# A change to a kernel

A Trainium2 kernel in Tile. Each change is traced through the code before it is run; then its result is given, and at the end why.

## The inputs

From the reference program:

~~~python
D_MODEL = 1024
BATCH = 1
SEQ = 256
DEPTH = 1
GMLP_WIDTH = D_MODEL
GMLP_GROUPS = 4
GMLP_CHUNK = 128
N_HEADS = 8
HEAD_DIM = D_MODEL // N_HEADS
ATTN_WIDTH = N_HEADS * HEAD_DIM
MOBA_BLOCK = 256
MOBA_TOPK = 3
MOBA_QCHUNK = 16
N_EXPERTS = 32
TOP_K = 4
D_EXPERT = D_MODEL
SWIGLU_LIMIT = 7.0
SWIGLU_ALPHA = 1.702
MOE_BLOCK = 256
LN_EPS = 1e-5
DEEPNORM_ALPHA = (2 * DEPTH) ** 0.25
DEEPNORM_BETA = (8 * DEPTH) ** -0.25
IN_SPLITS = (GMLP_WIDTH, GMLP_WIDTH, ATTN_WIDTH, ATTN_WIDTH, ATTN_WIDTH, D_MODEL, D_MODEL)
IN_COLS = sum(IN_SPLITS)
kernel_name = "hybrid_gmlp_moba_moe_deepnorm"
_drawn_inputs = setup_inputs
def setup_inputs(seed: int = 0) -> dict:
    key = jax.random.key(seed)
    ks = jax.random.split(key, 24)
    f32 = jnp.float32
    def nrm(k, shape, scale):
        return jax.random.normal(k, shape, f32) * scale
    D, L, E, F = D_MODEL, DEPTH, N_EXPERTS, D_EXPERT
    C, G = GMLP_CHUNK, GMLP_GROUPS
    return {
        "x": nrm(ks[0], (BATCH, SEQ, D), 1.0),
        "ln_in_g": 1.0 + nrm(ks[1], (D,), 0.02),
        "ln_in_b": nrm(ks[2], (D,), 0.02),
        "w_in": nrm(ks[3], (L, D, IN_COLS), D ** -0.5),
        "gmlp_ln_g": 1.0 + nrm(ks[4], (L, GMLP_WIDTH), 0.02),
        "gmlp_ln_b": nrm(ks[5], (L, GMLP_WIDTH), 0.02),
        "w_spatial": nrm(ks[6], (L, G, C, C), C ** -0.5),
        "b_spatial": 1.0 + nrm(ks[7], (L, G, C), 0.02),
        "w_branch_a": nrm(ks[8], (L, GMLP_WIDTH, D), GMLP_WIDTH ** -0.5),
        "w_branch_b": nrm(ks[9], (L, ATTN_WIDTH, D), ATTN_WIDTH ** -0.5),
        "w_out": nrm(ks[10], (L, D, D), DEEPNORM_BETA * D ** -0.5),
        "ln_mix_g": 1.0 + nrm(ks[11], (L, D), 0.02),
        "ln_mix_b": nrm(ks[12], (L, D), 0.02),
        "w_router": nrm(ks[13], (L, D, E), D ** -0.5),
        "b_router": nrm(ks[14], (L, E), 0.01),
        "w_up": nrm(ks[15], (L, E, D, 2 * F), D ** -0.5),
        "b_up": nrm(ks[16], (L, E, 2 * F), 0.01),
        "w_down": nrm(ks[17], (L, E, F, D), DEEPNORM_BETA * F ** -0.5),
        "b_down": nrm(ks[18], (L, E, D), 0.01),
        "ln_ffn_g": 1.0 + nrm(ks[19], (L, D), 0.02),
        "ln_ffn_b": nrm(ks[20], (L, D), 0.02),
    }
def setup_inputs(seed=0):
    import zlib
    import numpy as np
    out = dict(_drawn_inputs(seed))
    spreads = {}
    factors = {'gmlp_ln_g': 74.075,
     'gmlp_ln_b': 79.767,
     'b_spatial': 58.538,
     'b_router': 3.477,
     'b_up': 8.0,
     'b_down': 8.0,
     'ln_ffn_g': 23.04,
     'ln_ffn_b': 23.807}
    for name, (base, spread) in spreads.items():
        noise = np.random.default_rng([zlib.crc32(name.encode()), seed]).standard_normal(out[name].shape)
        drawn = base * np.exp(spread * noise) if base else spread * noise
        out[name] = __import__('jax').numpy.asarray(drawn.astype(out[name].dtype))
    for name, factor in factors.items():
        out[name] = (out[name] * factor).astype(out[name].dtype)
    return out
~~~

## The kernel

This version passes the check below. Parts that the changes do not touch are left out, as marked.

~~~python
from contextlib import ExitStack
import concourse.bass as bass
import concourse.tile as tile
from concourse import mybir
from concourse._compat import with_exitstack
FT = mybir.dt.float32
FR = mybir.dt.float32r
BF = mybir.dt.bfloat16
I32 = mybir.dt.int32
U32 = mybir.dt.uint32
AF = mybir.ActivationFunctionType
OP = mybir.AluOpType
AX = mybir.AxisListType
PSUM = bass.MemoryType.PSUM
P = 128
D = 1024
T = 2
NC = 8
H = 8
HD = 128
G = 4
NE = 32
TOPK = 4
CAP = 64
POOL_U = (0, 1, 3)
MS = {mybir.EngineType.PE}
STARTS = {mybir.EngineType.PE, mybir.EngineType.DVE, mybir.EngineType.Activation}
GRP = 4
NOV = 16
WIDE = (8, 20)
NV = NE + len(WIDE)
NB = NV + NOV
EPS = 1e-5
LIMIT = 7.0
SW_ALPHA = 1.702
ALPHA = 2.0 ** 0.25
@with_exitstack
def tile_kernel(ctx: ExitStack, tc: tile.TileContext, x, ln_in_g, ln_in_b, w_in, gmlp_ln_g, gmlp_ln_b,
# ... lines 39 to 41 left out
    keep = ctx.enter_context(tc.tile_pool(name="keep", bufs=1))
    ringp = ctx.enter_context(tc.tile_pool(name="ring", bufs=1))
    small = ctx.enter_context(tc.tile_pool(name="small", bufs=2))
    s1 = ExitStack()
    bank = {"pool": s1.enter_context(tc.tile_pool(name="psum1", bufs=1, space=PSUM)), "mm": 4, "tp": 2, "at": 2}
    def ps_mm():
        return bank["pool"].tile([P, 512], FT, name="mm", bufs=bank["mm"])
    def ps_tp():
        return bank["pool"].tile([P, 512], FT, name="tp", bufs=bank["tp"])
    def ps_at():
        return bank["pool"].tile([P, 512], FT, name="at", bufs=bank["at"])
    def bcast(src, n):
        return bass.AP(tensor=src.tensor, offset=src.offset, ap=[[0, P], [1, n]])
    x_t = x[0].rearrange("(t p) d -> p t d", p=P)
    out_t = out[0].rearrange("(t p) d -> p t d", p=P)
    R = [ringp.tile([P, 8192], FT, name=f"R{i}") for i in range(4)]
    xn = keep.tile([P, T, D], FT, name="xn")
    acc = keep.tile([P, T, D], FT, name="acc")
    for t in range(T):
        nc.sync.dma_start(xn[:, t], x_t[:, t])
    ident = keep.tile([P, P], FT, name="ident")
    nc.vector.memset(ident, 1.0)
    nc.gpsimd.affine_select(ident, ident, pattern=[[-1, P]], compare_op=OP.is_equal, fill=0.0, base=0,
                            channel_multiplier=1)
    mhalf = keep.tile([P, 1], FT, name="mhalf")
    nc.vector.memset(mhalf, -0.5)
    lnrow = keep.tile([2 * NC, P], FT, name="lnrow")
    nc.scalar.dma_start(lnrow[:NC], ln_in_g.rearrange("(c p) -> c p", p=P))
    nc.scalar.dma_start(lnrow[NC:], ln_in_b.rearrange("(c p) -> c p", p=P))
    lm = keep.tile([P, 2, NC], FT, name="lm")
    wr = keep.tile([P, NC, NE], FT, name="wr")
    rb = keep.tile([P, NE], FT, name="rb")
    bup = keep.tile([P, 512], FT, name="bup")
    def sub(r, lo, shape):
        n = shape[0] * shape[1] if len(shape) == 2 else shape[0]
        v = R[r][:, lo:lo + n]
        if len(shape) == 2:
            v = v.rearrange("p (a b) -> p a b", a=shape[0])
        return v
# ... lines 81 to 104 left out
    n_pieces = 2 * len(mats)
    def load_piece(i):
        src = mats[i // 2][:, (i % 2) * 512:(i % 2) * 512 + 512].rearrange("(c p) n -> p c n", p=P)
        dst = piece_v[i % 3]
        if i == 0:
            for j in range(4):
                nc.sync.dma_start(dst[:, 2 * j:2 * j + 2], src[:, 2 * j:2 * j + 2])
        else:
            nc.sync.dma_start(dst, src)
    wu = w_up[0].rearrange("e (p c) n -> e p (c n)", c=NC)
    wd = w_down[0].rearrange("e (p c) n -> e p (c n)", c=NC)
    block_pos = [p for p in range(NE) for _ in range(2 if p in WIDE else 1)]
    blocks = [[v for v in range(NV) if block_pos[v] == p] for p in range(NE)]
# ... lines 118 to 127 left out
    frees = {i: u for i, u in enumerate(uses) if u not in uses[i + 1:]}
    ring = {}
    expert_at = {0: 0, 1: 1}
    dyn = {}
    def load_next(slot):
        if len(ring) == len(order):
            return
        p, k = order[len(ring)]
        ring[p, k] = slot
        dst = R[slot]
        if p not in expert_at:
            expert_at[p] = nc.values_load(dyn["ids"][0:1, block_pos.index(p):block_pos.index(p) + 1],
                                          engines=[mybir.EngineType.SP], min_val=0, max_val=NE - 1)
        e = expert_at[p]
        row = (wd if k == "d" else wu)
        row = row[e] if isinstance(e, int) else row[bass.ds(e, 1)].rearrange("o p n -> (o p) n")
        src = row if k == "d" else row[:, 0:8192] if k == "a" else row[:, 8192:16384]
        if len(ring) == len(order):
            for j in range(4):
                nc.sync.dma_start(dst[:, j * 2048:(j + 1) * 2048], src[:, j * 2048:(j + 1) * 2048])
        else:
            nc.sync.dma_start(dst, src)
    for i in range(3):
        load_piece(i)
    sp1 = s1.enter_context(tc.tile_pool(name="s1", bufs=1))
# ... lines 153 to 163 left out
    mask1 = sp1.tile([P, 256], FT, name="mask1")
    nc.gpsimd.memset(mask1, 0.0)
    nc.gpsimd.affine_select(mask1, mask1, pattern=[[-1, 256]], compare_op=OP.is_ge, fill=-3.0e38, base=128,
                            channel_multiplier=1)
    hTh = sp1.tile([P, NC, 256], FR, name="hTh")
    hTl = sp1.tile([P, NC, 256], FR, name="hTl")
    yTh = sp1.tile([P, NC, 256], FR, name="yTh")
    yTl = sp1.tile([P, NC, 256], FR, name="yTl")
    def ln_stats(src):
        st = small.tile([P, 2, 6], FT, name="st")
        for j in range(2):
            nc.vector.bn_stats(st[:, j], src[:, j * 512:(j + 1) * 512])
        mv = small.tile([P, 4], FT, name="mv")
        nc.vector.bn_aggr(mv[:, 0:2], st)
        nc.vector.tensor_scalar(mv[:, 2:3], mv[:, 1:2], EPS, None, op0=OP.add)
        nc.gpsimd.tensor_tensor(mv[:, 3:4], mv[:, 2:3], mhalf, op=OP.pow)
        def finish(dst):
            nc.vector.tensor_scalar(dst, src, mv[:, 0:1], mv[:, 3:4], op0=OP.subtract, op1=OP.mult)
        return finish
    def ln_norm(src, dst):
        ln_stats(src)(dst)
    def split_psum(ps, hi, lo):
        nc.scalar.activation(hi, ps, AF.Copy)
        nc.vector.tensor_tensor(lo, ps, hi.bitcast(FT), op=OP.subtract)
    lnc = sp1.tile([P, 2, NC], FT, name="lnc")
    def first_T(j):
        ps = ps_tp() if j < 2 else ps_at()
# ... lines 191 to 201 left out
        nc.vector.tensor_tensor(hTl[:, 2 * j:2 * j + 2], tmp[:, o:o + 2], hTh[:, 2 * j:2 * j + 2].bitcast(FT),
                                op=OP.subtract)
    nc.gpsimd.affine_select(ws_raw, ws_raw, pattern=[[0, G], [-1, P]], compare_op=OP.is_ge, fill=0.0, base=0,
                            channel_multiplier=1)
    bsT = sp1.tile([P, G], FT, name="bsT")
    def spatial_prep():
        ps = ps_tp()
        for g in range(G):
            nc.tensor.transpose(ps[:, g * P:(g + 1) * P], ws_raw[:, g], ident)
        nc.scalar.activation(wsT, ps.rearrange("p (g s) -> p g s", g=G), AF.Copy)
        ps = ps_tp()
        nc.tensor.transpose(ps[:, :G], bs_raw, ident[:G, :G])
        nc.vector.tensor_copy(bsT, ps[:, :G])
    def to_T(src, dh, dl, halves=(0, 1)):
        for hf in halves:
            for t in range(T):
                ps = ps_tp()
                for i in range(4):
                    c = 4 * hf + i
                    nc.tensor.transpose(ps[:, i * P:(i + 1) * P], src[:, t, c * P:(c + 1) * P], ident)
                v = ps.rearrange("p (c q) -> p c q", c=4)
                split_psum(v, dh[:, 4 * hf:4 * hf + 4, t * P:(t + 1) * P], dl[:, 4 * hf:4 * hf + 4, t * P:(t + 1) * P])
    def gmlp_norm():
        for t in range(T):
            ln_norm(va[:, t], va[:, t])
            nc.gpsimd.tensor_tensor(va[:, t], va[:, t], gmlp_gb[:, 0], op=OP.mult)
            nc.gpsimd.tensor_tensor(va[:, t], va[:, t], gmlp_gb[:, 1], op=OP.add)
    def spatial():
# ... lines 230 to 241 left out
        to_T(ua, yTh, yTl)
    def qk_T(src, dst, hf):
        for j in range(2):
            ps = ps_tp()
            for i in range(2):
                hd = 4 * hf + 2 * j + i
                for t in range(T):
                    o = i * 256 + t * P
                    nc.tensor.transpose(ps[:, o:o + P], src[:, t, hd * HD:(hd + 1) * HD], ident)
            hd = 4 * hf + 2 * j
            nc.scalar.activation(dst[:, hd:hd + 2], ps.rearrange("p (h q) -> p h q", h=2), AF.Copy)
    nmax = sp1.tile([P, 2, H], FT, name="nmax")
    ssum = sp1.tile([P, 2, H], FT, name="ssum")
    srec = sp1.tile([P, 2, H], FT, name="srec")
    SCALE = HD ** -0.5
# ... lines 257 to 305 left out
    def split(u):
        if u >= len(units):
            return
        i, j = units[u]
        w = piece_v[i % 3][:, 2 * j:2 * j + 2]
        hi = sp1.tile([P, 2, 512], FR, name="whi", bufs=3)
        lo = sp1.tile([P, 2, 512], FR, name="wlo", bufs=3)
        nc.scalar.activation(hi, w, AF.Copy)
        eng = nc.gpsimd if u in POOL_U else nc.vector
        eng.tensor_tensor(lo, w, hi.bitcast(FT), op=OP.subtract)
        wsplit[u] = (hi, lo)
    def evac(i, ps):
        nm, hf = names[i // 2], i % 2
        s = slice(hf * 512, hf * 512 + 512)
        for t in range(T):
            p = ps[t]
            if nm == "va":
                nc.scalar.activation(va[:, t, s], p, AF.Gelu)
            elif nm == "ua":
                nc.scalar.activation(ua[:, t, s], p, AF.Gelu)
            elif nm == "q":
                nc.scalar.activation(q_s[:, t, s], p, AF.Copy)
            elif nm == "k":
                nc.scalar.activation(k_s[:, t, s], p, AF.Copy)
            elif nm == "v":
                nc.scalar.activation(v_s[:, t, s], p, AF.Copy)
            elif nm == "ga":
                nc.scalar.activation(G1[:, t, s], p, AF.Sigmoid)
            elif nm == "gb":
                nc.scalar.activation(G2[:, t, s], p, AF.Sigmoid)
            elif nm == "A":
                nc.vector.tensor_tensor(G1[:, t, s], p, G1[:, t, s], op=OP.mult)
            elif nm == "B":
                nc.vector.tensor_tensor(G2[:, t, s], p, G2[:, t, s], op=OP.mult)
                nc.vector.tensor_tensor(G1[:, t, s], G1[:, t, s], G2[:, t, s], op=OP.add)
            else:
                nc.vector.scalar_tensor_tensor(acc[:, t, s], acc[:, t, s], ALPHA, p, op0=OP.mult, op1=OP.add)
    LOOK = 2
    def product(i, first=None):
        a_h, a_l = {"A": (yTh, yTl), "B": (yTh, yTl)}.get(names[i // 2], (hTh, hTl))
        ps = [ps_mm(), ps_mm()]
        for j in range(4):
            u = 4 * i + j
            split(u + LOOK)
            if first and 0 < j < 3:
                first(j + 1)
            hi, lo = wsplit.pop(u)
            todo = [(k, cc, t) for cc in range(2) for t in range(T) for k in range(3)]
            for k, cc, t in sorted(todo, key=lambda q: q[0]) if first else todo:
                c = 2 * j + cc
                nc.tensor.matmul(ps[t], (a_l if k == 1 else a_h)[:, c, t * P:(t + 1) * P], (lo if k == 2 else hi)[:, cc],
                                 start=c == 0 and k == 0, stop=c == NC - 1 and k == 2)
        return ps
    with tc.manual_schedule(engines=STARTS):
        ps = ps_at()
# ... lines 361 to 371 left out
    for i in range(n_pieces):
        nm, hf = names[i // 2], i % 2
        ps = product(i) if i else ps0
        if i:
            evac(i, ps)
        else:
            for t in range(T):
                nc.gpsimd.tensor_tensor(acc[:, t], xn[:, t], lnin_gb[:, 0], op=OP.mult)
                nc.gpsimd.tensor_tensor(acc[:, t], acc[:, t], lnin_gb[:, 1], op=OP.add)
            spatial_prep()
        if i + 3 < n_pieces:
            load_piece(i + 3)
        if nm == "va" and hf == 1:
            gmlp_norm()
        if nm == "q":
# ... lines 387 to 393 left out
        if nm == "A" and hf == 1:
            attend()
            load_next(2)
            load_next(3)
        if nm == "B":
            to_T(G1, hTh, hTl, (hf,))
    load_next(0)
    s1.close()
    bank.update(pool=ctx.enter_context(tc.tile_pool(name="psum2", bufs=1, space=PSUM, reuse_waits="tile")), mm=5, tp=1)
    sp2 = ctx.enter_context(tc.tile_pool(name="s2", bufs=1, reuse_waits="tile"))
    xT = [sp2.tile([P, NC, GRP * CAP], FT, name=f"xT{i}") for i in range(2)]
    AA = sp2.tile([P, 2048], FT, name="AA")
    hT2 = AA.rearrange("p (c q) -> p c q", c=NC)
    g_bc = xT[1][:, 0:4].rearrange("p c q -> p (c q)")
    bd = xT[1][:NE + 1, 4:8].rearrange("p c q -> p (c q)")
    nc.gpsimd.dma_start(g_bc, bcast(ln_mix_g[0], D))
    nc.gpsimd.dma_start(bd[:NE], b_down[0])
    nc.gpsimd.dma_start(bd[NE:NE + 1], ln_mix_b)
    iota_e = sp2.tile([P, NE], FT, name="iota_e")
    nc.gpsimd.iota(iota_e, pattern=[[1, NE]], base=0, channel_multiplier=0, allow_small_or_imprecise_dtypes=True)
    iota_s = sp2.tile([P, P], FT, name="iota_s")
    nc.gpsimd.iota(iota_s.rearrange("p (a s) -> p a s", a=2), pattern=[[0, 2], [1, CAP]], base=1, channel_multiplier=0, allow_small_or_imprecise_dtypes=True)
    ones = sp2.tile([P, P], BF, name="ones")
    nc.vector.memset(ones, 1.0)
    before = sp2.tile([P, P], BF, name="before")
    nc.gpsimd.affine_select(before, ones, pattern=[[1, P]], compare_op=OP.is_gt, fill=0.0, base=0,
                            channel_multiplier=-1)
    iota_p = sp2.tile([P, 1], FT, name="iota_p")
    nc.gpsimd.iota(iota_p, pattern=[[0, 1]], base=0, channel_multiplier=1, allow_small_or_imprecise_dtypes=True)
    iota_pn = sp2.tile([P, 4], FT, name="iota_pn")
    nc.gpsimd.iota(iota_pn, pattern=[[-1, 4]], base=0, channel_multiplier=1, allow_small_or_imprecise_dtypes=True)
    onesf = sp2.tile([NE, P], FT, name="onesf")
    nc.vector.memset(onesf, 1.0)
    pos_of = sp2.tile([NE, NB], FT, name="pos_of")
    off = sp2.tile([NE, NB], FT, name="off")
    nc.vector.memset(off[:, :NV], 0.0)
    seconds = [block_pos.index(w) + 1 for w in WIDE]
    for i, (lo, hi) in enumerate(zip([0] + seconds, seconds + [NV])):
        nc.gpsimd.iota(pos_of[:, lo:hi], pattern=[[1, hi - lo]], base=lo - i, channel_multiplier=0,
                       allow_small_or_imprecise_dtypes=True)
    for v in seconds:
        nc.vector.memset(off[:, v:v + 1], float(CAP))
    nc.gpsimd.iota(pos_of[:, NV:], pattern=[[1, NOV]], base=0, channel_multiplier=0, allow_small_or_imprecise_dtypes=True)
    ps = ps_at()
    for c in range(NC):
        nc.tensor.matmul(ps[:, :NE], lm[:, 1, c:c + 1].to_broadcast([P, P]), wr[:, c], start=c == 0, stop=c == NC - 1)
    nc.vector.tensor_tensor(rb, ps[:, :NE], rb, op=OP.add)
    wrg = wr
    nc.vector.tensor_tensor(wrg, wr, lm[:, 0, :, None].to_broadcast([P, NC, NE]), op=OP.mult)
    gates = sp2.tile([P, T, NE + 1], FT, name="gates")
    nc.vector.memset(gates[:, :, NE], ALPHA)
    maskb = sp2.tile([P, T, NE], BF, name="maskb")
    rk = sp2.tile([P, T, NE], FT, name="rk")
    zn = xn
    for t in range(T):
        zp = zn[:, t].rearrange("p (c q) -> p q c", c=NC)
        st = small.tile([P, 2, 6], FT, name="st")
        for j in range(2):
            nc.vector.bn_stats(st[:, j], acc[:, t, j * 512:(j + 1) * 512])
        mv = small.tile([P, 4], FT, name="mv")
        nc.vector.bn_aggr(mv[:, 0:2], st)
        nc.vector.tensor_scalar(mv[:, 2:3], mv[:, 1:2], EPS, None, op0=OP.add)
        nc.gpsimd.tensor_tensor(mv[:, 3:4], mv[:, 2:3], mhalf, op=OP.pow)
        nc.vector.tensor_scalar(zp, acc[:, t].rearrange("p (q c) -> p q c", c=NC), mv[:, 0:1], mv[:, 3:4],
                                op0=OP.subtract, op1=OP.mult)
        for j in range(2):
            ps = ps_tp()
            for i in range(4):
                c = 4 * j + i
                nc.tensor.transpose(ps[:, i * P:(i + 1) * P], zn[:, t, c * P:(c + 1) * P], ident)
            nc.scalar.activation(hT2[:, 4 * j:4 * j + 4, t * P:(t + 1) * P], ps.rearrange("p (c q) -> p c q", c=4),
                                 AF.Copy)
        ps = ps_at()
        for c in range(NC):
            nc.tensor.matmul(ps[:, :NE], hT2[:, c, t * P:(t + 1) * P], wrg[:, c], start=c == 0, stop=c == NC - 1)
        lg = sp2.tile([P, NE], FT, name="lg", bufs=2)
        nc.vector.tensor_tensor(lg, ps[:, :NE], rb, op=OP.add)
        v8 = sp2.tile([P, 8], FT, name="v8", bufs=2)
        nc.vector.max(v8, lg)
        i8 = sp2.tile([P, 8], U32, name="i8", bufs=2)
        nc.vector.max_index(i8, v8, lg)
        i4 = sp2.tile([P, TOPK], FT, name="i4", bufs=2)
        nc.vector.tensor_copy(i4, i8[:, :TOPK])
        eq = sp2.tile([P, NE, TOPK], FT, name="eq", bufs=1)
        nc.vector.tensor_tensor(eq, iota_e[:, :, None].to_broadcast([P, NE, TOPK]),
                                i4[:, None, :].to_broadcast([P, NE, TOPK]), op=OP.is_equal)
        mk = sp2.tile([P, NE], FT, name="mk", bufs=2)
        nc.vector.tensor_reduce(mk, eq, axis=AX.X, op=OP.add)
        nc.vector.tensor_copy(maskb[:, t], mk)
        ps = ps_at()
        nc.tensor.matmul(ps[:, :NE], before, maskb[:, t], start=True, stop=t == 0)
        if t:
            nc.tensor.matmul(ps[:, :NE], ones, maskb[:, 0], start=False, stop=True)
        nc.vector.scalar_tensor_tensor(rk[:, t], ps[:, :NE], 1.0, mk, op0=OP.add, op1=OP.mult)
        nv = sp2.tile([P, 4], FT, name="nv", bufs=2)
        nc.vector.tensor_scalar(nv[:, 0:1], v8[:, 0:1], -1.0, None, op0=OP.mult)
        ex = sp2.tile([P, NE], FT, name="ex", bufs=1)
        nc.scalar.activation(ex, lg, AF.Exp, bias=nv[:, 0:1])
        nc.vector.scalar_tensor_tensor(ex, ex, 1.0, mk, op0=OP.mult, op1=OP.mult, accum_out=nv[:, 1:2])
        nc.vector.reciprocal(nv[:, 2:3], nv[:, 1:2])
        nc.vector.tensor_scalar(gates[:, t, :NE], ex, nv[:, 2:3], None, op0=OP.mult)
    def one_hot(rank_cols, n):
        pt = sp2.tile([P, T, GRP, P], FT, name="pt", bufs=2)
        for t in range(T):
            nc.vector.tensor_tensor(pt[:, t, :n], iota_s[:, None, :].to_broadcast([P, n, P]),
                                    rank_cols(t)[:, :, None].to_broadcast([P, n, P]), op=OP.is_equal)
        return pt
    def gather(pt, dst, n):
        w = n * CAP
        for j in range(4):
            ps = ps_at()
            for i in range(2):
                c = 2 * j + i
                for t in range(T):
                    nc.tensor.matmul(ps[:, i * w:(i + 1) * w], zn[:, t, c * P:(c + 1) * P], pt[:, t, :n, :CAP],
                                     start=t == 0, stop=t == T - 1)
            for i in range(2):
                c = 2 * j + i
                if i:
                    nc.vector.tensor_scalar(dst[:, c, :w], ps[:, i * w:(i + 1) * w], lm[:, 0, c:c + 1],
                                            lm[:, 1, c:c + 1], op0=OP.mult, op1=OP.add)
                else:
                    nc.scalar.activation(dst[:, c, :w], ps[:, i * w:(i + 1) * w], AF.Identity,
                                         scale=lm[:, 0, c:c + 1], bias=lm[:, 1, c:c + 1])
    def scatter_T(pt, i):
        ps = ps_at()
        for t in range(T):
            nc.tensor.transpose(ps[:, t * P:(t + 1) * P], pt[:, t, i], ident)
        qt = sp2.tile([P, T, P], FR, name="qt", bufs=2)
        nc.vector.tensor_copy(qt, ps[:, :T * P].rearrange("p (t q) -> p t q", t=T))
        return qt
    def up_bias(ps, sel):
        for h in range(2):
            for j in range(2):
                nc.tensor.matmul(ps[h][j * CAP:(j + 1) * CAP], sel(2 * j + h), bup, start=True, stop=False)
    def up_mm(ps, w, xs, c0, last, hooks=None):
        v = w.rearrange("p (c n) -> p c n", c=4)
        order = [(h, c) for h in range(2) for c in range(4)] if last else [(h, c) for c in range(4) for h in range(2)]
        for n, (h, c) in enumerate(order):
            for j in range(2):
                nc.tensor.matmul(ps[h][j * CAP:(j + 1) * CAP], xs[:, c0 + c],
                                 v[:, c, j * D + h * 512:j * D + h * 512 + 512], start=False,
                                 stop=last and c == 3)
            for f in (hooks or {}).get(n, []):
                f()
    def swiglu(ps, act):
        av = act.rearrange("p (c q) -> p q c", c=NC)
        for h in range(2):
            gg = sp2.tile([CAP, 512], FT, name="gg", bufs=2)
            sg = sp2.tile([CAP, 512], FT, name="sg", bufs=2)
            uu = av[:, h * 64:(h + 1) * 64]
            nc.vector.tensor_scalar(gg, ps[h][:CAP], LIMIT, None, op0=OP.min)
            nc.scalar.activation(sg, gg, AF.Sigmoid, scale=SW_ALPHA)
            nc.vector.tensor_scalar(uu, ps[h][CAP:].rearrange("p (q c) -> p q c", c=NC), LIMIT, -LIMIT, op0=OP.min,
                                    op1=OP.max)
            nc.gpsimd.tensor_tensor(gg, gg, sg, op=OP.mult)
            nc.vector.scalar_tensor_tensor(uu, uu, 1.0, gg.rearrange("p (q c) -> p q c", c=NC), op0=OP.add, op1=OP.mult)
    def act_T(act):
        ps = ps_tp()
        for c in range(NC):
            nc.tensor.transpose(ps[:, c * CAP:(c + 1) * CAP], act[:, c * P:(c + 1) * P], ident[:CAP, :CAP])
        at = sp2.tile([P, NC, CAP], FT, name="actT", bufs=2)
        nc.vector.tensor_copy(at, ps.rearrange("p (c q) -> p c q", c=NC))
        return at
    def down(at, w):
        py = ps_mm()
        v = w.rearrange("p (c n) -> p c n", c=NC)
        for c in range(NC):
            for j in range(2):
                nc.tensor.matmul(py[j * CAP:(j + 1) * CAP], at[:, c], v[:, c, j * 512:(j + 1) * 512], start=c == 0,
                                 stop=c == NC - 1)
        y = sp2.tile([P, 2, 512], FR, name="y", bufs=1)
        for j in range(2):
            a, b = (slice(0, CAP), slice(CAP, P)) if j == 0 else (slice(CAP, P), slice(0, CAP))
            nc.scalar.activation(y[a, j], py[a], AF.Copy)
            nc.vector.tensor_tensor(y[b, j], py[a], y[a, j].bitcast(FT), op=OP.subtract)
        return y
    def combine(y, qt, gate, ts=range(T)):
        for t in ts:
            for j in range(2):
                ps = ps_at()
                nc.tensor.matmul(ps, qt[:, t], y[:, j], start=True, stop=True)
                a = acc[:, t, j * 512:(j + 1) * 512]
                nc.vector.scalar_tensor_tensor(a, ps, gate(t), a, op0=OP.mult, op1=OP.add)
    tab = sp2.tile([P, 2 * T + 1, NB], FT, name="tab")
    ids = sp2.tile([P, NB], I32, name="ids")
    left = sp2.tile([P, 1], I32, name="left")
    sel = sp2.tile([P, NV, 4], FT, name="sel")
# ... lines 582 to 585 left out
    cm = sp2.tile([P, 48], FT, name="cm")
    perm = sp2.tile([NE, NB], FT, name="perm")
    shift = sp2.tile([NE, NB], FT, name="shift")
    nw = len(WIDE)
    def place_counts():
        ps = ps_at()
        for t in range(T):
            nc.tensor.matmul(ps[:, :NE], ones, maskb[:, t], start=t == 0, stop=t == T - 1)
        for t in range(T):
            nc.tensor.matmul(ps[:NE, NE:NE + 1], maskb[:, t], ones[:, 0:1], start=t == 0, stop=t == T - 1)
        nc.vector.tensor_copy(cm[:, :NE], ps[:, :NE])
        nc.vector.tensor_copy(cm[:NE, 40:41], ps[:NE, NE:NE + 1])
        nc.vector.memset(cm[:, 0:2], -1.0)
        v8 = sp2.tile([P, 8], FT, name="v8", bufs=2)
        nc.vector.max(v8, cm[:, :NE])
        i8 = sp2.tile([P, 8], U32, name="i8", bufs=2)
        nc.vector.max_index(i8, v8, cm[:, :NE])
        nc.vector.tensor_copy(cm[:, 32:32 + nw], i8[:, :nw])
        nc.vector.tensor_scalar(cm[:NE, 34:34 + nw], cm[:NE, 32:32 + nw], iota_p[:NE], None, op0=OP.is_equal)
        nc.vector.tensor_reduce(cm[:NE, 36:37], cm[:NE, 34:34 + nw], axis=AX.X, op=OP.add)
        nb = sp2.tile([NE, 2], BF, name="nb")
        nc.vector.tensor_scalar(nb[:, 0:1], cm[:NE, 36:37], -1.0, 1.0, op0=OP.mult, op1=OP.add)
        c = cm[:NE]
        nc.vector.scalar_tensor_tensor(c[:, 41:42], c[:, 36:37], -float(CAP), c[:, 40:41], op0=OP.mult, op1=OP.add)
        nc.vector.tensor_scalar(c[:, 38:39], c[:, 41:42], float(CAP), None, op0=OP.is_gt)
        for j in (2, 3):
            nc.vector.scalar_tensor_tensor(c[:, 38:39], c[:, 41:42], float(j * CAP), c[:, 38:39], op0=OP.is_gt, op1=OP.add)
        nc.vector.tensor_copy(nb[:, 1:2], c[:, 38:39])
        return nb
    def place_table(nb):
        c = cm[:NE]
        ps = ps_at()
        nc.tensor.matmul(ps[:NE, 0:2], before[:NE, :NE], nb, start=True, stop=True)
        nc.tensor.matmul(ps[:, 2:3], ones[:NE], nb[:, 1:2], start=True, stop=True)
        nc.vector.tensor_copy(left, ps[:, 2:3])
        nc.vector.tensor_copy(c[:, 42:44], ps[:NE, 0:2])
        nc.vector.tensor_copy(c[:, 44:45], c[:, 42:43])
        for i, w in enumerate(WIDE):
            nc.vector.scalar_tensor_tensor(c[:, 44:45], c[:, 42:43], float(w - i), c[:, 44:45], op0=OP.is_ge, op1=OP.add)
        nc.vector.tensor_tensor(c[:, 44:45], c[:, 44:45], nb[:, 0:1], op=OP.mult)
        for i, w in enumerate(WIDE):
            nc.vector.scalar_tensor_tensor(c[:, 44:45], c[:, 34 + i:35 + i], float(w), c[:, 44:45], op0=OP.mult, op1=OP.add)
        nc.vector.tensor_scalar(perm[:, :NV], pos_of[:, :NV], c[:, 44:45], None, op0=OP.is_equal)
        nc.vector.tensor_tensor(c[:, 45:46], c[:, 43:44], c[:, 38:39], op=OP.add)
        nc.vector.tensor_scalar(perm[:, NV:], pos_of[:, NV:], c[:, 45:46], None, op0=OP.is_lt)
        nc.vector.scalar_tensor_tensor(perm[:, NV:], pos_of[:, NV:], c[:, 43:44], perm[:, NV:], op0=OP.is_ge, op1=OP.mult)
        nc.vector.tensor_tensor(c[:, 46:47], c[:, 36:37], c[:, 43:44], op=OP.subtract)
        nc.vector.tensor_scalar(c[:, 46:47], c[:, 46:47], 1.0, float(CAP), op0=OP.add, op1=OP.mult)
        nc.vector.tensor_scalar(off[:, NV:], pos_of[:, NV:], float(CAP), c[:, 46:47], op0=OP.mult, op1=OP.add)
        nc.vector.scalar_tensor_tensor(shift, off, -1.0, perm, op0=OP.mult, op1=OP.mult)
        ps = ps_at()
        for t in range(T):
            nc.tensor.matmul(ps[:, t * 64:t * 64 + NB], rkT[:, t], perm, start=True, stop=False)
            nc.tensor.matmul(ps[:, t * 64:t * 64 + NB], onesf, shift, start=False, stop=True)
            nc.tensor.matmul(ps[:, (T + t) * 64:(T + t) * 64 + NB], gT[:NE, t], perm, start=True, stop=True)
        nc.tensor.matmul(ps[:, 2 * T * 64:2 * T * 64 + NB], iota_p[:NE].to_broadcast([NE, P]), perm, start=True, stop=True)
        nc.vector.tensor_copy(tab, ps[:, :(2 * T + 1) * 64].rearrange("p (a b) -> p a b", b=64)[:, :, :NB])
        nc.vector.tensor_copy(ids, tab[:, 2 * T])
        e4 = sp2.tile([P, NV], FT, name="e4")
        nc.vector.tensor_scalar(e4, tab[:, 2 * T, :NV], 4.0, None, op0=OP.mult)
        nc.vector.tensor_tensor(sel, iota_pn[:, None, :].to_broadcast([P, NV, 4]),
                                e4[:, :, None].to_broadcast([P, NV, 4]), op=OP.is_equal)
    def residual():
        for t in range(T):
            nc.gpsimd.tensor_tensor(acc[:, t].rearrange("p (q c) -> p q c", c=NC),
                                    zn[:, t].rearrange("p (c q) -> p q c", c=NC),
                                    g_bc.rearrange("p (q c) -> p q c", c=NC), op=OP.mult)
            for j in range(2):
                ps = ps_at()
                nc.tensor.matmul(ps, gT[:, t], bd[:, j * 512:(j + 1) * 512], start=True, stop=True)
                a = acc[:, t, j * 512:(j + 1) * 512]
                nc.vector.scalar_tensor_tensor(a, a, ALPHA, ps, op0=OP.mult, op1=OP.add)
    groups = [(0, 2)] + [(v, v + GRP) for v in range(2, NV, GRP)]
    group_of = {v: g for g, (lo, hi) in enumerate(groups) for v in range(lo, hi)}
    pts = {}
    def gather_group(g):
        lo, hi = groups[g]
        cols = (lambda t: rk[:, t, lo:hi]) if g == 0 else (lambda t: tab[:, t, lo:hi])
        pts[g] = one_hot(cols, hi - lo)
        gather(pts[g], xT[g % 2], hi - lo)
    ups, acts, actTs, qts, downs = {}, {}, {}, {}, {}
    def gate(v):
        return (lambda t: gates[:, t, v:v + 1]) if v < 2 else (lambda t: tab[:, T + t, v:v + 1])
    def add_half(v, t):
        combine(downs[v], qts[v], gate(v), [t])
    def turn(v):
        actTs[v] = act_T(acts.pop(v))
    def step(kind, v):
        p = block_pos[v]
        if kind == "a":
            g = group_of[v]
            i = v - groups[g][0]
            xs = xT[g % 2][:, :, i * CAP:(i + 1) * CAP]
            ups[v] = ([ps_mm(), ps_mm()], xs)
            if v < 2:
                up_bias(ups[v][0], lambda n: ident[:, 4 * v + n:4 * v + n + 1].to_broadcast([P, CAP]))
            else:
                up_bias(ups[v][0], lambda n: sel[:, v, n:n + 1].to_broadcast([P, CAP]))
            hooks = {}
            if p and p < NE - 1 and v == blocks[p][-1]:
                for n, u in zip((5, 7), blocks[p - 1]):
                    hooks[n] = [lambda u=u: turn(u)]
            up_mm(ups[v][0], R[ring[p, "a"]], xs, 0, False, hooks)
        elif kind == "b":
            ps, xs = ups.pop(v)
            hooks = {}
            for n, u in zip((1, 4), list(downs)):
                hooks.setdefault(n + 1, []).append(lambda u=u: add_half(u, 0))
                hooks.setdefault(n + 2, []).append(lambda u=u: (add_half(u, 1), downs.pop(u)))
            up_mm(ps, R[ring[p, "b"]], xs, 4, True, hooks)
            acts[v] = AA[:CAP, (v % 2) * D:(v % 2) * D + D]
            swiglu(ps, acts[v])
        else:
            if v in acts:
                turn(v)
            g = group_of[v]
            qts[v] = scatter_T(pts[g], v - groups[g][0])
            downs[v] = down(actTs.pop(v), R[ring[p, "d"]])
    with tc.manual_schedule(engines=MS):
        load_next(1)
        ps = ps_tp()
        for t in range(T):
            nc.tensor.transpose(ps[:NE + 1, t * P:(t + 1) * P], gates[:, t], ident)
            nc.tensor.transpose(ps[:NE, (T + t) * P:(T + t + 1) * P], rk[:, t], ident)
        nb = place_counts()
        gather_group(0)
        nc.scalar.activation(gT, ps[:NE + 1, :T * P].rearrange("p (t q) -> p t q", t=T), AF.Copy)
        nc.scalar.activation(rkT, ps[:NE, T * P:2 * T * P].rearrange("p (t q) -> p t q", t=T), AF.Copy)
        for i, (kind, v) in enumerate(steps):
            step(kind, v)
            if i == 0:
                place_table(nb)
                residual()
            if i in frees:
                load_next(ring[frees[i]])
            if kind == "d" and v < NV - 2:
                g = group_of[v + 1]
                if v + 1 == groups[g][0] + 1 and g + 1 < len(groups):
# ... lines 724 to 732 left out
    with tc.For_i(0, n_left) as i:
        cur = sp2.tile([P, 2 * T + 1, 1], FT, name="cur")
        nc.vector.tensor_copy(cur, tab[:, :, bass.ds(i + NV, 1)])
        idx = sp2.tile([P, 1], I32, name="idx")
# ... lines 737 to 742 left out
        e4 = sp2.tile([P, 1], FT, name="e4l")
        nc.vector.tensor_scalar(e4, cur[:, 2 * T], 4.0, None, op0=OP.mult)
        sl = sp2.tile([P, 4], FT, name="sl")
        nc.vector.tensor_scalar(sl, iota_pn, e4, None, op0=OP.is_equal)
        pt = one_hot(lambda t: cur[:, t], 1)
        xs = xT[0][:, :, :CAP]
        gather(pt, xs, 1)
        ps = [ps_mm(), ps_mm()]
# ... lines 751 to 762 left out
_INS = ['x', 'ln_in_g', 'ln_in_b', 'w_in', 'gmlp_ln_g', 'gmlp_ln_b', 'w_spatial', 'b_spatial', 'w_branch_a',
        'w_branch_b', 'w_out', 'ln_mix_g', 'ln_mix_b', 'w_router', 'b_router', 'w_up', 'b_up', 'w_down', 'b_down',
        'ln_ffn_g', 'ln_ffn_b']
_OUTS = [((1, 256, 1024), 'float32')]
def kernel(**inputs):
# ... lines 768 to 774 left out
    for name in _INS:
        a = _np.ascontiguousarray(inputs[name])
        arrays[f"in_{name}_dram"] = a
        args.append(nc.dram_tensor(f"in_{name}_dram", a.shape, _mybir.dt.from_np(a.dtype), kind="ExternalInput").ap())
    for i, (shape, dtype) in enumerate(_OUTS):
        dt = _mybir.dt.from_np(_np.dtype(dtype))
        args.append(nc.dram_tensor(f"out_{i}_dram", shape, dt, kind="ExternalOutput").ap())
# ... lines 782 to 787 left out
~~~

## The check

Each version is built for the chip and then run in the instruction-level simulator with its race detector on. The run must end, and the outputs must be finite and agree with the reference within bounds. A version can fail by a data race, a semaphore race, a deadlock, NaN or inf, wrong values, a read of memory that it has not written, or a refusal by the build. The simulator fills memory that was never written with NaN and refuses most reads of bytes that still belong to an earlier tile. Tile gives a tile its slot at its first write; tiles of one tag take their slots in the order in which the code first writes them, while other ready work may be reordered; a deadlock over slots is found when the kernel is built.

## Change 1, to the kernel above

~~~diff
--- before.py
+++ after.py
@@ -204,6 +204,41 @@
     nc.gpsimd.affine_select(ws_raw, ws_raw, pattern=[[0, G], [-1, P]], compare_op=OP.is_ge, fill=0.0, base=0,
                             channel_multiplier=1)
     bsT = sp1.tile([P, G], FT, name="bsT")
+    def constants():
+        iota_e = keep.tile([P, NE], FT, name="iota_e")
+        nc.gpsimd.iota(iota_e, pattern=[[1, NE]], base=0, channel_multiplier=0, allow_small_or_imprecise_dtypes=True)
+        iota_s = keep.tile([P, P], FT, name="iota_s")
+        nc.gpsimd.iota(iota_s.rearrange("p (a s) -> p a s", a=2), pattern=[[0, 2], [1, CAP]], base=1, channel_multiplier=0, allow_small_or_imprecise_dtypes=True)
+        ones = keep.tile([P, P], BF, name="ones")
+        nc.vector.memset(ones, 1.0)
+        before = keep.tile([P, P], BF, name="before")
+        nc.gpsimd.affine_select(before, ones, pattern=[[1, P]], compare_op=OP.is_gt, fill=0.0, base=0,
+                                channel_multiplier=-1)
+        iota_p = keep.tile([P, 1], FT, name="iota_p")
+        nc.gpsimd.iota(iota_p, pattern=[[0, 1]], base=0, channel_multiplier=1, allow_small_or_imprecise_dtypes=True)
+        iota_pn = keep.tile([P, 4], FT, name="iota_pn")
+        nc.gpsimd.iota(iota_pn, pattern=[[-1, 4]], base=0, channel_multiplier=1, allow_small_or_imprecise_dtypes=True)
+        onesf = keep.tile([NE, P], FT, name="onesf")
+        nc.vector.memset(onesf, 1.0)
+        pos_of = keep.tile([NE, NB], FT, name="pos_of")
+        off = keep.tile([NE, NB], FT, name="off")
+        nc.vector.memset(off[:, :NV], 0.0)
+        seconds = [block_pos.index(w) + 1 for w in WIDE]
+        for i, (lo, hi) in enumerate(zip([0] + seconds, seconds + [NV])):
+            nc.gpsimd.iota(pos_of[:, lo:hi], pattern=[[1, hi - lo]], base=lo - i, channel_multiplier=0,
+                           allow_small_or_imprecise_dtypes=True)
+        for v in seconds:
+            nc.vector.memset(off[:, v:v + 1], float(CAP))
+        nc.gpsimd.iota(pos_of[:, NV:], pattern=[[1, NOV]], base=0, channel_multiplier=0, allow_small_or_imprecise_dtypes=True)
+        return iota_e, iota_s, ones, before, iota_p, iota_pn, onesf, pos_of, off
+    def router_prep():
+        ps = ps_at()
+        for c in range(NC):
+            nc.tensor.matmul(ps[:, :NE], lm[:, 1, c:c + 1].to_broadcast([P, P]), wr[:, c], start=c == 0, stop=c == NC - 1)
+        nc.vector.tensor_tensor(rb, ps[:, :NE], rb, op=OP.add)
+        wrg = wr
+        nc.vector.tensor_tensor(wrg, wr, lm[:, 0, :, None].to_broadcast([P, NC, NE]), op=OP.mult)
+        return wrg
     def spatial_prep():
         ps = ps_tp()
         for g in range(G):
@@ -314,10 +349,10 @@
         eng = nc.gpsimd if u in POOL_U else nc.vector
         eng.tensor_tensor(lo, w, hi.bitcast(FT), op=OP.subtract)
         wsplit[u] = (hi, lo)
-    def evac(i, ps):
+    def evac(i, ps, ts=range(T)):
         nm, hf = names[i // 2], i % 2
         s = slice(hf * 512, hf * 512 + 512)
-        for t in range(T):
+        for t in ts:
             p = ps[t]
             if nm == "va":
                 nc.scalar.activation(va[:, t, s], p, AF.Gelu)
@@ -372,13 +407,22 @@
     for i in range(n_pieces):
         nm, hf = names[i // 2], i % 2
         ps = product(i) if i else ps0
-        if i:
+        if i == n_pieces - 1:
+            ps_last = ps
+        elif i:
             evac(i, ps)
-        else:
+        if i == n_pieces - 2:
+            z_st = [small.tile([P, 2, 6], FT, name="st") for _ in range(T)]
+            for t in range(T):
+                nc.vector.bn_stats(z_st[t][:, 0], acc[:, t, :512])
+        if i == 0:
             for t in range(T):
                 nc.gpsimd.tensor_tensor(acc[:, t], xn[:, t], lnin_gb[:, 0], op=OP.mult)
                 nc.gpsimd.tensor_tensor(acc[:, t], acc[:, t], lnin_gb[:, 1], op=OP.add)
             spatial_prep()
+            iota_e, iota_s, ones, before, iota_p, iota_pn, onesf, pos_of, off = constants()
+        if i == 4:
+            wrg = router_prep()
         if i + 3 < n_pieces:
             load_piece(i + 3)
         if nm == "va" and hf == 1:
@@ -398,6 +442,7 @@
         if nm == "B":
             to_T(G1, hTh, hTl, (hf,))
     load_next(0)
+    load_next(1)
     s1.close()
     bank.update(pool=ctx.enter_context(tc.tile_pool(name="psum2", bufs=1, space=PSUM, reuse_waits="tile")), mm=5, tp=1)
     sp2 = ctx.enter_context(tc.tile_pool(name="s2", bufs=1, reuse_waits="tile"))
@@ -409,98 +454,17 @@
     nc.gpsimd.dma_start(g_bc, bcast(ln_mix_g[0], D))
     nc.gpsimd.dma_start(bd[:NE], b_down[0])
     nc.gpsimd.dma_start(bd[NE:NE + 1], ln_mix_b)
-    iota_e = sp2.tile([P, NE], FT, name="iota_e")
-    nc.gpsimd.iota(iota_e, pattern=[[1, NE]], base=0, channel_multiplier=0, allow_small_or_imprecise_dtypes=True)
-    iota_s = sp2.tile([P, P], FT, name="iota_s")
-    nc.gpsimd.iota(iota_s.rearrange("p (a s) -> p a s", a=2), pattern=[[0, 2], [1, CAP]], base=1, channel_multiplier=0, allow_small_or_imprecise_dtypes=True)
-    ones = sp2.tile([P, P], BF, name="ones")
-    nc.vector.memset(ones, 1.0)
-    before = sp2.tile([P, P], BF, name="before")
-    nc.gpsimd.affine_select(before, ones, pattern=[[1, P]], compare_op=OP.is_gt, fill=0.0, base=0,
-                            channel_multiplier=-1)
-    iota_p = sp2.tile([P, 1], FT, name="iota_p")
-    nc.gpsimd.iota(iota_p, pattern=[[0, 1]], base=0, channel_multiplier=1, allow_small_or_imprecise_dtypes=True)
-    iota_pn = sp2.tile([P, 4], FT, name="iota_pn")
-    nc.gpsimd.iota(iota_pn, pattern=[[-1, 4]], base=0, channel_multiplier=1, allow_small_or_imprecise_dtypes=True)
-    onesf = sp2.tile([NE, P], FT, name="onesf")
-    nc.vector.memset(onesf, 1.0)
-    pos_of = sp2.tile([NE, NB], FT, name="pos_of")
-    off = sp2.tile([NE, NB], FT, name="off")
-    nc.vector.memset(off[:, :NV], 0.0)
-    seconds = [block_pos.index(w) + 1 for w in WIDE]
-    for i, (lo, hi) in enumerate(zip([0] + seconds, seconds + [NV])):
-        nc.gpsimd.iota(pos_of[:, lo:hi], pattern=[[1, hi - lo]], base=lo - i, channel_multiplier=0,
-                       allow_small_or_imprecise_dtypes=True)
-    for v in seconds:
-        nc.vector.memset(off[:, v:v + 1], float(CAP))
-    nc.gpsimd.iota(pos_of[:, NV:], pattern=[[1, NOV]], base=0, channel_multiplier=0, allow_small_or_imprecise_dtypes=True)
-    ps = ps_at()
-    for c in range(NC):
-        nc.tensor.matmul(ps[:, :NE], lm[:, 1, c:c + 1].to_broadcast([P, P]), wr[:, c], start=c == 0, stop=c == NC - 1)
-    nc.vector.tensor_tensor(rb, ps[:, :NE], rb, op=OP.add)
-    wrg = wr
-    nc.vector.tensor_tensor(wrg, wr, lm[:, 0, :, None].to_broadcast([P, NC, NE]), op=OP.mult)
     gates = sp2.tile([P, T, NE + 1], FT, name="gates")
     nc.vector.memset(gates[:, :, NE], ALPHA)
-    maskb = sp2.tile([P, T, NE], BF, name="maskb")
-    rk = sp2.tile([P, T, NE], FT, name="rk")
-    zn = xn
-    for t in range(T):
-        zp = zn[:, t].rearrange("p (c q) -> p q c", c=NC)
-        st = small.tile([P, 2, 6], FT, name="st")
-        for j in range(2):
-            nc.vector.bn_stats(st[:, j], acc[:, t, j * 512:(j + 1) * 512])
-        mv = small.tile([P, 4], FT, name="mv")
-        nc.vector.bn_aggr(mv[:, 0:2], st)
-        nc.vector.tensor_scalar(mv[:, 2:3], mv[:, 1:2], EPS, None, op0=OP.add)
-        nc.gpsimd.tensor_tensor(mv[:, 3:4], mv[:, 2:3], mhalf, op=OP.pow)
-        nc.vector.tensor_scalar(zp, acc[:, t].rearrange("p (q c) -> p q c", c=NC), mv[:, 0:1], mv[:, 3:4],
-                                op0=OP.subtract, op1=OP.mult)
-        for j in range(2):
-            ps = ps_tp()
-            for i in range(4):
-                c = 4 * j + i
-                nc.tensor.transpose(ps[:, i * P:(i + 1) * P], zn[:, t, c * P:(c + 1) * P], ident)
-            nc.scalar.activation(hT2[:, 4 * j:4 * j + 4, t * P:(t + 1) * P], ps.rearrange("p (c q) -> p c q", c=4),
-                                 AF.Copy)
-        ps = ps_at()
-        for c in range(NC):
-            nc.tensor.matmul(ps[:, :NE], hT2[:, c, t * P:(t + 1) * P], wrg[:, c], start=c == 0, stop=c == NC - 1)
-        lg = sp2.tile([P, NE], FT, name="lg", bufs=2)
-        nc.vector.tensor_tensor(lg, ps[:, :NE], rb, op=OP.add)
-        v8 = sp2.tile([P, 8], FT, name="v8", bufs=2)
-        nc.vector.max(v8, lg)
-        i8 = sp2.tile([P, 8], U32, name="i8", bufs=2)
-        nc.vector.max_index(i8, v8, lg)
-        i4 = sp2.tile([P, TOPK], FT, name="i4", bufs=2)
-        nc.vector.tensor_copy(i4, i8[:, :TOPK])
-        eq = sp2.tile([P, NE, TOPK], FT, name="eq", bufs=1)
-        nc.vector.tensor_tensor(eq, iota_e[:, :, None].to_broadcast([P, NE, TOPK]),
-                                i4[:, None, :].to_broadcast([P, NE, TOPK]), op=OP.is_equal)
-        mk = sp2.tile([P, NE], FT, name="mk", bufs=2)
-        nc.vector.tensor_reduce(mk, eq, axis=AX.X, op=OP.add)
-        nc.vector.tensor_copy(maskb[:, t], mk)
-        ps = ps_at()
-        nc.tensor.matmul(ps[:, :NE], before, maskb[:, t], start=True, stop=t == 0)
-        if t:
-            nc.tensor.matmul(ps[:, :NE], ones, maskb[:, 0], start=False, stop=True)
-        nc.vector.scalar_tensor_tensor(rk[:, t], ps[:, :NE], 1.0, mk, op0=OP.add, op1=OP.mult)
-        nv = sp2.tile([P, 4], FT, name="nv", bufs=2)
-        nc.vector.tensor_scalar(nv[:, 0:1], v8[:, 0:1], -1.0, None, op0=OP.mult)
-        ex = sp2.tile([P, NE], FT, name="ex", bufs=1)
-        nc.scalar.activation(ex, lg, AF.Exp, bias=nv[:, 0:1])
-        nc.vector.scalar_tensor_tensor(ex, ex, 1.0, mk, op0=OP.mult, op1=OP.mult, accum_out=nv[:, 1:2])
-        nc.vector.reciprocal(nv[:, 2:3], nv[:, 1:2])
-        nc.vector.tensor_scalar(gates[:, t, :NE], ex, nv[:, 2:3], None, op0=OP.mult)
     def one_hot(rank_cols, n):
         pt = sp2.tile([P, T, GRP, P], FT, name="pt", bufs=2)
         for t in range(T):
             nc.vector.tensor_tensor(pt[:, t, :n], iota_s[:, None, :].to_broadcast([P, n, P]),
                                     rank_cols(t)[:, :, None].to_broadcast([P, n, P]), op=OP.is_equal)
         return pt
-    def gather(pt, dst, n):
+    def gather(pt, dst, n, js=range(4)):
         w = n * CAP
-        for j in range(4):
+        for j in js:
             ps = ps_at()
             for i in range(2):
                 c = 2 * j + i
@@ -658,11 +622,12 @@
     groups = [(0, 2)] + [(v, v + GRP) for v in range(2, NV, GRP)]
     group_of = {v: g for g, (lo, hi) in enumerate(groups) for v in range(lo, hi)}
     pts = {}
-    def gather_group(g):
+    def gather_group(g, js=range(4)):
         lo, hi = groups[g]
-        cols = (lambda t: rk[:, t, lo:hi]) if g == 0 else (lambda t: tab[:, t, lo:hi])
-        pts[g] = one_hot(cols, hi - lo)
-        gather(pts[g], xT[g % 2], hi - lo)
+        if g not in pts:
+            cols = (lambda t: rk[:, t, lo:hi]) if g == 0 else (lambda t: tab[:, t, lo:hi])
+            pts[g] = one_hot(cols, hi - lo)
+        gather(pts[g], xT[g % 2], hi - lo, js)
     ups, acts, actTs, qts, downs = {}, {}, {}, {}, {}
     def gate(v):
         return (lambda t: gates[:, t, v:v + 1]) if v < 2 else (lambda t: tab[:, T + t, v:v + 1])
@@ -670,22 +635,26 @@
         combine(downs[v], qts[v], gate(v), [t])
     def turn(v):
         actTs[v] = act_T(acts.pop(v))
+    def start_up(v):
+        g = group_of[v]
+        i = v - groups[g][0]
+        ups[v] = ([ps_mm(), ps_mm()], xT[g % 2][:, :, i * CAP:(i + 1) * CAP])
+        if v < 2:
+            up_bias(ups[v][0], lambda n: ident[:, 4 * v + n:4 * v + n + 1].to_broadcast([P, CAP]))
+        else:
+            up_bias(ups[v][0], lambda n: sel[:, v, n:n + 1].to_broadcast([P, CAP]))
+    def finish_up(v):
+        p = block_pos[v]
+        hooks = {}
+        if p and p < NE - 1 and v == blocks[p][-1]:
+            for n, u in zip((5, 7), blocks[p - 1]):
+                hooks[n] = [lambda u=u: turn(u)]
+        up_mm(ups[v][0], R[ring[p, "a"]], ups[v][1], 0, False, hooks)
     def step(kind, v):
         p = block_pos[v]
         if kind == "a":
-            g = group_of[v]
-            i = v - groups[g][0]
-            xs = xT[g % 2][:, :, i * CAP:(i + 1) * CAP]
-            ups[v] = ([ps_mm(), ps_mm()], xs)
-            if v < 2:
-                up_bias(ups[v][0], lambda n: ident[:, 4 * v + n:4 * v + n + 1].to_broadcast([P, CAP]))
-            else:
-                up_bias(ups[v][0], lambda n: sel[:, v, n:n + 1].to_broadcast([P, CAP]))
-            hooks = {}
-            if p and p < NE - 1 and v == blocks[p][-1]:
-                for n, u in zip((5, 7), blocks[p - 1]):
-                    hooks[n] = [lambda u=u: turn(u)]
-            up_mm(ups[v][0], R[ring[p, "a"]], xs, 0, False, hooks)
+            start_up(v)
+            finish_up(v)
         elif kind == "b":
             ps, xs = ups.pop(v)
             hooks = {}
@@ -701,21 +670,92 @@
             g = group_of[v]
             qts[v] = scatter_T(pts[g], v - groups[g][0])
             downs[v] = down(actTs.pop(v), R[ring[p, "d"]])
+    maskb = sp2.tile([P, T, NE], BF, name="maskb")
+    rk = sp2.tile([P, T, NE], FT, name="rk")
+    zn = xn
+    def z_stats(t):
+        evac(n_pieces - 1, ps_last, [t])
+        st = z_st[t]
+        nc.vector.bn_stats(st[:, 1], acc[:, t, 512:])
+        mv = small.tile([P, 4], FT, name="mv")
+        nc.vector.bn_aggr(mv[:, 0:2], st)
+        nc.vector.tensor_scalar(mv[:, 2:3], mv[:, 1:2], EPS, None, op0=OP.add)
+        nc.gpsimd.tensor_tensor(mv[:, 3:4], mv[:, 2:3], mhalf, op=OP.pow)
+        return mv
+    with tc.manual_schedule(engines=STARTS):
+        mvs = [z_stats(t) for t in range(T)]
+        ups0 = start_up(0)
+        for t in range(T):
+            nc.vector.tensor_scalar(zn[:, t].rearrange("p (c q) -> p q c", c=NC),
+                                    acc[:, t].rearrange("p (q c) -> p q c", c=NC), mvs[t][:, 0:1], mvs[t][:, 3:4],
+                                    op0=OP.subtract, op1=OP.mult)
+        logit_ps = []
+        for t in range(T):
+            halves = [(ps_tp if t == 0 else ps_at)(), (ps_at if t == 0 else ps_mm)()]
+            for j in range(2):
+                for i in range(4):
+                    c = 4 * j + i
+                    nc.tensor.transpose(halves[j][:, i * P:(i + 1) * P], zn[:, t, c * P:(c + 1) * P], ident)
+                dst = hT2[:, 4 * j:4 * j + 4, t * P:(t + 1) * P]
+                src = halves[j].rearrange("p (c q) -> p c q", c=4)
+                if j:
+                    nc.vector.tensor_copy(dst, src)
+                else:
+                    nc.scalar.activation(dst, src, AF.Copy)
+        picks = []
+        for t in range(T):
+            ps = ps_mm()
+            for c in range(NC):
+                nc.tensor.matmul(ps[:, :NE], hT2[:, c, t * P:(t + 1) * P], wrg[:, c], start=c == 0, stop=c == NC - 1)
+            lg = sp2.tile([P, NE], FT, name="lg", bufs=2)
+            nc.vector.tensor_tensor(lg, ps[:, :NE], rb, op=OP.add)
+            v8 = sp2.tile([P, 8], FT, name="v8", bufs=2)
+            nc.vector.max(v8, lg)
+            i8 = sp2.tile([P, 8], U32, name="i8", bufs=2)
+            nc.vector.max_index(i8, v8, lg)
+            i4 = sp2.tile([P, TOPK], FT, name="i4", bufs=2)
+            nc.vector.tensor_copy(i4, i8[:, :TOPK])
+            eq = sp2.tile([P, NE, TOPK], FT, name="eq", bufs=1)
+            nc.vector.tensor_tensor(eq, iota_e[:, :, None].to_broadcast([P, NE, TOPK]),
+                                    i4[:, None, :].to_broadcast([P, NE, TOPK]), op=OP.is_equal)
+            with nc.allow_low_precision(reason="zeros and ones"):
+                nc.vector.tensor_reduce(maskb[:, t], eq, axis=AX.X, op=OP.add)
+            picks.append((ps, lg, v8))
+        for t in range(T):
+            ps = picks[t][0][:, NE:2 * NE]
+            nc.tensor.matmul(ps, before, maskb[:, t], start=True, stop=t == 0)
+            if t:
+                nc.tensor.matmul(ps, ones, maskb[:, 0], start=False, stop=True)
+            nc.vector.scalar_tensor_tensor(rk[:, t], ps, 1.0, maskb[:, t], op0=OP.add, op1=OP.mult)
+        gather_group(0, range(2))
+        finish_up(0)
+        gather_group(0, range(2, 4))
+        for t in range(T):
+            _, lg, v8 = picks[t]
+            nv = sp2.tile([P, 4], FT, name="nv", bufs=2)
+            nc.vector.tensor_scalar(nv[:, 0:1], v8[:, 0:1], -1.0, None, op0=OP.mult)
+            ex = sp2.tile([P, NE], FT, name="ex", bufs=1)
+            nc.scalar.activation(ex, lg, AF.Exp, bias=nv[:, 0:1])
+            nc.vector.scalar_tensor_tensor(ex, ex, 1.0, maskb[:, t], op0=OP.mult, op1=OP.mult, accum_out=nv[:, 1:2])
+            nc.vector.reciprocal(nv[:, 2:3], nv[:, 1:2])
+            nc.vector.tensor_scalar(gates[:, t, :NE], ex, nv[:, 2:3], None, op0=OP.mult)
+        nb = place_counts()
     with tc.manual_schedule(engines=MS):
-        load_next(1)
+        load_next(ring[frees[0]])
+        step("b", 0)
+        load_next(ring[frees[1]])
         ps = ps_tp()
         for t in range(T):
             nc.tensor.transpose(ps[:NE + 1, t * P:(t + 1) * P], gates[:, t], ident)
             nc.tensor.transpose(ps[:NE, (T + t) * P:(T + t + 1) * P], rk[:, t], ident)
-        nb = place_counts()
-        gather_group(0)
         nc.scalar.activation(gT, ps[:NE + 1, :T * P].rearrange("p (t q) -> p t q", t=T), AF.Copy)
         nc.scalar.activation(rkT, ps[:NE, T * P:2 * T * P].rearrange("p (t q) -> p t q", t=T), AF.Copy)
+        place_table(nb)
+        residual()
         for i, (kind, v) in enumerate(steps):
+            if i < 2:
+                continue
             step(kind, v)
-            if i == 0:
-                place_table(nb)
-                residual()
             if i in frees:
                 load_next(ring[frees[i]])
             if kind == "d" and v < NV - 2:
~~~

### Trace

1. Hunks, in order.
 - `constants()` builds nine tables in `keep` rather than `sp2`; `router_prep()` takes one `at` bank of `psum1` and rewrites `rb` and `wr`.
 - `evac` gains `ts`.
 - The piece loop keeps piece 19's banks as `ps_last`, writes `z_st[t][:, 0]` at piece 18, and calls `constants` at 0 and `router_prep` at 4.
 - `load_next(1)` moves before `s1.close()`.
 - The old prologue and router loop go.
 - `gather` and `gather_group` take `js`; step "a" splits into `start_up` and `finish_up`.
 - A new STARTS block does statistics, zn, logits, mask, ranks, expert 0's first half, gates and counts.
 - The MS block runs `step("b", 0)` and two loads before `place_table` and `residual`, and skips the first two steps.

2. Constants. Each name is returned and bound under its old name at piece 0. Per-partition bytes: iota_e 128, iota_s 512, ones 256, before 256, iota_p 4, iota_pn 16, onesf 512, pos_of 200, off 200, together 2084. Does phase one overflow?
 - Visible: R 131072, xn and acc 16384, ident 512, mhalf 4, lnrow 512, lm 64, wr 1024, rb 128, bup 2048, small 128.
 - In `sp1`: mask1 1024, four transposed operands 32768, whi and wlo 24576, lnc 64, bsT 16, the three softmax rows 192.
 - The sum is 210516; with 2084 it is 212600. The Trainium skill puts usable SBUF at about 208 KiB, or about 212,800. That leaves about 200 bytes before padding and unprinted tiles. Whether `ws_raw`, `wsT` and the score tiles are views of R is not printed, so no exact total can be formed. This remains a real build risk.

3. Router prep at piece 4. It reads `lm[:, 1]`, `wr` and `rb`, then overwrites `rb` and `wr`. Their loads, and the writer of `lm`, are in left-out lines. Bias product before scaling is the old order, and Tile tracks the write after read on `wr`. The PSUM tile has tag `at` and is evacuated by the next vector instruction. No printed line puts `lm`'s writer after piece 4, so nothing here shows a fault.

4. Piece loop. `n_pieces` is `2 * len(mats)`, which is 20 if the ten evac branches are the ten matrices. Piece 0 still skips evac. Piece 18 evacuates columns 0:512 of `acc`, and `bn_stats(z_st[t][:, 0], acc[:, t, :512])` follows. Piece 19 is held back; `z_stats` evacuates 512: and fills `st[:, 1]`. `st` has two buffers and both are held; `gmlp_norm` is the earlier user and no printed allocation falls between. `mv` has two buffers for two live tiles. Both halves are written before `bn_aggr`.

5. `ps_last` belongs to `psum1`, yet `evac(n_pieces - 1, ps_last, [t])` comes after `s1.close()`. Can `up_bias` overwrite those banks first? Both `z_stats` calls precede `start_up(0)` in the text, and `psum2` has `reuse_waits="tile"`. A release is described as depending on all accessors of its tile, and is generated after tracing. Under that rule the first matmul of an `mm` tile waits for the vector reads of its old bank, since those reads are accessors. How the builder treats an access after the pool's close is not stated beyond this, so the point is ordered on the printed model but remains the most delicate read.

6. PSUM slots in the STARTS block. `mm` has 5: `start_up(0)` takes 2, the t=1 second half takes 1, the two logits take 2, total 5. `tp` has 1: the t=0 first half. `at` has 2: the t=0 second half and the t=1 first half. Gathers then rotate `at`, whose copies precede them. `ups[0]` stays open until `step("b", 0)`, and no sixth `mm` is asked for earlier. No slot cycle forms.

7. Accumulation bits. Logits fill `ps[:, :NE]`; ranks later start in `ps[:, NE:2 * NE]` of the same bank. The Trainium skill says a first matmul clears bits over the whole bank for the quadrants it writes, without touching data. The logits group is complete and already added into `lg`, so no partial sum is lost. For t=1 the `start=False` matmul adds to the columns just set. `up_bias` starts on partitions 0–63 and 64–127, which are separate quadrants.

8. Mask. `tensor_reduce(maskb[:, t], eq, ...)` writes bf16 under `allow_low_precision`. The values are 0 or 1 and exact. `rk` and `ex` then take maskb as their second tensor, one PSUM input at most. The vector engine converts operands, so this is legal. `eq` and `ex` have one buffer and are consumed in vector order.

9. Gather split. `range(2)` writes xT[0] c = 0..3 and `finish_up(0)` reads c0 + c = 0..3. `range(2, 4)` writes c = 4..7, read by `step("b", 0)`. With g=0, w is 128 and expert 0 uses columns 0:64. `pts[0]` is made once. `hooks` is empty for p = 0 and `downs` is empty at that first b. `acts[0]` reuses AA columns 0:1024, which the logits read earlier through hT2; the tracked overlap orders swiglu after them.

10. Tags `v8` and `i8` have two buffers; `place_counts` asks for a third after the ex loop's last reads of `v8`, and `i8` is consumed earlier. That closes with vector order.

11. Early ring loads. Slots 2, 3, 0 and 1 take the first four entries, and `frees[0]` and `frees[1]` the fifth and sixth. Could the sixth need `ids`, which `place_table` now writes later? `expert_at` holds 0 and 1, so only p = 2 would. The hook `turn(0)` in a(1) puts d(0) after a(1), and `turn(1)` in a(2) puts d(1) after a(2). If `order` follows use, the sixth entry is (2, "a"), and `values_load` would read unwritten ids. If it lists each expert's a, b, d, the sixth is (1, "d") and safe. The definitions of `order` and `steps` are left out, so this stays open; a failure here would be an unwritten read.

12. `residual` needs gT and zn; gT is copied before it, and it rewrites acc after the zn reads. Outside `place_table`, `tab` is first read by group 1, after `place_table`. `g_bc` and `bd` live in xT[1], which is not gathered until later.

13. Weighing. No printed line forces a failure. The riskiest new access is the `ps_last` read after close, closed by releases depending on all accessors and by its place before `start_up(0)`. The unseen load order comes next, as an unwritten read, then the tight phase-one space, as a refusal. The forecast is a narrow pass.

Verdict before the run: it passes the check (chance of passing: 50 in 100).

### Result

The version read memory that it had not written, or went out of bounds.

~~~text
RuntimeError: Attempt to read data for sbuf tensor ids_1893 (id: 213) accessed memory that's potentially conflicting with
  - yTl_115 (line 171, id: 23)
~~~

## Trying a fix

Step 11 found this unwritten read: `ids_1893` (id 213) is read over bytes of `yTl_115` (line 171, id 23), so `values_load` precedes `place_table`'s write. The sixth entry is then likely (2, "a"), requested by `load_next(ring[frees[1]])`. Only that load needs to follow the table; the fifth likely belongs to expert 0 or 1.

~~~diff
--- before.py
+++ after.py
@@ -744,5 +744,4 @@
         load_next(ring[frees[0]])
         step("b", 0)
-        load_next(ring[frees[1]])
         ps = ps_tp()
         for t in range(T):
@@ -752,4 +751,5 @@
         nc.scalar.activation(rkT, ps[:NE, T * P:2 * T * P].rearrange("p (t q) -> p t q", t=T), AF.Copy)
         place_table(nb)
+        load_next(ring[frees[1]])
         residual()
         for i, (kind, v) in enumerate(steps):
~~~

`ids` is written in `place_table` before the sixth load reads it, and that slot is still released by `step("b", 0)`. The order of ring loads stays the same, and no tile or byte is added. The left-out `order` could still put expert 2 fifth, which would fail in the same way. The late `ps_last` reads and the new STARTS block may hide a second fault, but a pass is likelier. Chance of passing: 82 in 100.

The patched version passed the check.

The run confirms that the sixth load alone had to move: the fifth still precedes `place_table` and reads no unwritten `ids`, so its position is 0 or 1. Naming the sixth (2, "a") stays a guess at the left-out `order`. The patch cures the fault, and the patched version was not run on a chip. It gives up that load's head start over the table; the rest of the change stays.

## Why change 1 failed

The deciding rule comes from the check: most reads of bytes that still belong to an earlier tile are refused, and this one was. Before the change, the four loads ahead of `place_table` were the first four ring entries, and every `frees` load followed it. That order protected the index.

A chip would be harmed too. By the code, Tile adds no wait that orders this read behind the write placed later, so SP would take stale `yTl` bits as the expert index, and `expert_at` would keep it for every later load of that position.

The trace in hindsight. Step 11 reached the place but left it open: "this stays open". Step 13 then ranked it below the `ps_last` read and forecast a pass. The definition of `order` is left out, but printed lines pointed one way. `frees` is indexed like `steps`, so `uses` follows step order, and `order` most plausibly does too.

`turn(1)` inside a(2) pops `acts`, so d(1) must come after a(2). Positions 0 and 1 then give at most five entries ahead of (2, "a"), so a sixth load reaches position 2. Step 11 named a per-expert order as the other case and did not weigh the two.

The `ps_last` read of step 5 passed the check, since the patched version keeps it after `s1.close()`. The space risk of step 2 is settled for the build, since the patched version keeps `constants()`.

To carry over. When a change hoists a prefetch above the code that computes its index, count the entries already loaded and find the first whose index is read from a tile rather than a constant. That entry must come after the tile's write.
